# A change to a kernel

A Trainium2 kernel in raw Bass. Each change is traced through the code before it is run; then its result is given, and at the end why.

## The inputs

From the reference program:

~~~python
D_MODEL = 1024
BATCH = 1
SEQ = 512
DEPTH = 2
CTX_LEN = 256
GRID_W = 64
N_MIXERS = 4
GROUP_W = D_MODEL // N_MIXERS
D_MIX = GROUP_W * N_MIXERS
HEAD_DIM = 64
HG_DK = 64
HG_DV = 64
HG_HEADS = GROUP_W // HG_DV
HG_CHUNK = 64
GA_HEADS = GROUP_W // HEAD_DIM
GA_KV = GA_HEADS // 2
DF_V = 64
DF_QK = DF_V // 2
DF_HEADS = GROUP_W // DF_V
WN_HEADS = GROUP_W // HEAD_DIM
WN_KV = WN_HEADS // 2
WINDOW = 128
Q_BLOCK = 128
ROPE_THETA = 10000.0
LN_EPS = 1e-5
RMS_EPS = 1e-6
IN_WIDTHS = (
    HG_HEADS * HG_DK, HG_HEADS * HG_DV, HG_HEADS * HG_DK, HG_HEADS * HG_DK,
    GA_HEADS * HEAD_DIM, GA_KV * HEAD_DIM, GA_KV * HEAD_DIM,
    DF_HEADS * 2 * DF_QK, DF_HEADS * 2 * DF_QK, DF_HEADS * DF_V,
    WN_HEADS * HEAD_DIM, WN_KV * HEAD_DIM, WN_KV * HEAD_DIM,
    D_MIX,
)
IN_WIDTH = sum(IN_WIDTHS)
SPLIT_AT = tuple(int(v) for v in np.cumsum(IN_WIDTHS)[:-1])
DEPTH_2 = 1
MIX_W = D_MODEL // N_MIXERS
N_Q_HEADS = MIX_W // HEAD_DIM
N_KV_HEADS = 2
GMLP_GROUPS = 4
def setup_inputs(seed=0):
    out = dict(first_inputs(seed))
    for name, value in second_inputs(seed + 1).items():
        if name != "x":
            out[name + "_2"] = value
    return out
def setup_inputs(seed=0):
    import zlib
    import numpy as np
    out = dict(_drawn_inputs(seed))
    spreads = {}
    factors = {'ctx': 2.81,
     'b_ada': 4.551,
     'hg_lb_logits': 8.0,
     'hg_norm_g': 23.847,
     'ga_q_norm_g': 27.336,
     'ga_k_norm_g': 26.377,
     'df_lambda': 5.825,
     'df_subln_g': 35.593,
     'wn_sink': 64.0}
    for name, (base, spread) in spreads.items():
        noise = np.random.default_rng([zlib.crc32(name.encode()), seed]).standard_normal(out[name].shape)
        drawn = base * np.exp(spread * noise) if base else spread * noise
        out[name] = __import__('jax').numpy.asarray(drawn.astype(out[name].dtype))
    for name, factor in factors.items():
        out[name] = (out[name] * factor).astype(out[name].dtype)
    return out
~~~

## The kernel

This version passes the check below. Parts that the changes do not touch are left out, as marked.

~~~python
import math
from contextlib import ExitStack
import numpy as np
import concourse.bass as bass
from concourse import mybir
from concourse.alu_op_type import AluOpType as ALU
F32 = mybir.dt.float32
U8 = mybir.dt.uint8
I32 = mybir.dt.int32
F32R = mybir.dt.float32r
ACT = mybir.ActivationFunctionType
AX = mybir.AxisListType.X
P = 128
D = 1024
KT = D // P
SEQ, CTX = 512, 256
TOK = SEQ + CTX
LT, CT = SEQ // P, CTX // P
TT = LT + CT
DEPTH = 2
GRID_W = 64
HD = 64
DQ = 32
NH, NKV = 4, 2
IN_W = 3840
C_AQ, C_AI, C_FF, C_FB, C_B, C_C, C_CV, C_D, C_G = 0, 256, 512, 768, 1024, 1536, 2048, 2304, 2816
N_CMP, CMP_LEN, CMP_STRIDE, CMP_HID = 31, 32, 16, 128
# ... lines 28 to 31 left out
RMS_EPS, LN_EPS = 1e-6, 1e-5
# ... lines 33 to 39 stand in the diff
FM2 = (768, 896, 1548, 1804, 1676, 1932, 2316, 2572, 2444, 2700, 2060, 2188)
N1, N2, BS, CB, CW, SW, BG = 0, 8, 16, 20, 22, 84, 90
BRANCHES = ("cmp", "sel", "win")
# ... lines 43 to 47 left out
class Steps:
    def __init__(self, sem):
        self.sem, self.count, self.value, self.counted = sem, 0, {}, False
# ... lines 51 to 57 left out
    def at(self, *name):
        assert name in self.value or not self.counted, name
        return self.sem, self.value.get(name, 1)
    def now(self):
        return self.sem, self.count
class Loads:
    def __init__(self, sem):
        self.sem, self.count, self.value, self.counted = sem, 0, {}, False
# ... lines 66 to 72 left out
    def at(self, *name):
        assert name in self.value or not self.counted, name
        return self.sem, self.value.get(name, 1)
    def now(self):
        return self.sem, self.count
class Weights:
    def __init__(self, slots, sems):
        self.slots, self.sems = slots, sems
        self.source, self.dims, self.place, self.split = [], [], {}, []
    def add(self, key, source, dims, split=False):
        self.place[key] = len(self.source)
        self.source.append(source)
        self.dims.append(dims)
        self.split.append(split)
# ... lines 87 to 89 left out
    def view(self, *key):
        return self.view_of(self.place[key])
    def landed(self, *key):
        n = self.place[key]
        return self.sems[n % N_SLOTS], 16 * (n // N_SLOTS + 1)
    def number(self, *key):
        return self.place[key]
def alongside(main, n_main, filler, n_filler):
    done = 0
    for i, _ in enumerate(main):
        while done * n_main < (i + 1) * n_filler:
            if next(filler, None) is None:
                break
            done += 1
    for _ in filler:
        pass
def run(stream):
    for _ in stream:
# ... lines 108 to 113 left out
    return ap.rearrange("p (n s h) -> p n s h", s=2, h=h)
# ... lines 115 to 124 stand in the diff
    def wide(key, w, k):
        ring.add(key, w[k * P:(k + 1) * P, :].rearrange("p (k n) -> p k n", k=1), (1, D), True)
    for n in range(4):
        rows(("ada", 0, n), a["w_ada"][0], 512 * n, 512)
    for l in range(DEPTH):
        w = a["w_in"][l]
        for t in range(2):
# ... lines 132 to 142 stand in the diff
        if l < DEPTH - 1:
            for l_, n in later_ada(l):
                rows(("ada", l_, n), a["w_ada"][l_], 512 * n, 512)
# ... lines 146 to 166 left out
def build(nc, a, out):
    ctx = ExitStack()
    with ctx:
# ... lines 170 to 189 stand in the diff
                if len(dims) == 3:
                    return ap.rearrange("p (a b c) -> p a b c", a=dims[0], b=dims[1])
                return ap
            def cut_at(self, at, *dims):
                self.at = at
# ... lines 195 to 205 stand in the diff
        level_mask = tile("level_mask", [7, P], U8)
        cos64, sin64 = tile("cos64", [LT, HD]), tile("sin64", [LT, HD])
# ... lines 208 to 212 left out
        ada_t = tile("ada_t", [DEPTH, 24, 2])
# ... lines 214 to 223 left out
        def bank(b):
            return psum[:, b, :]
        slots = [R_RING.cut(SLOT) for _ in range(N_SLOTS)]
        ring = Weights(slots, [sem(f"weights_{i}") for i in range(N_SLOTS)])
        list_weights(ring, a)
        stage = R_TMP.cut(P)
# ... lines 230 to 238 stand in the diff
        gain_b = R_TMP.cut(384)
        t_small = R_TMP.cut(3, 24)
        stage_x = [base[:, R_WORK.start + i * D:R_WORK.start + (i + 1) * D] for i in range(TT)]
# ... lines 242 to 251 stand in the diff
        queries_t, heads_t = R_V.cut_at(0, 2, 256), R_V.cut(2, 256)
        o_bcd = R_WORK.cut_at(R_WORK.size - TT * D, TT * 768).rearrange("p (m n) -> p m n", m=TT)
# ... lines 254 to 310 left out
        def steps(name):
            every_steps.append(Steps(sem(name)))
            return every_steps[-1]
        def loads(name):
            every_steps.append(Loads(sem(name)))
# ... lines 316 to 319 left out
        stage_ended = steps("stage_ended")
        mm_done, turn_done = steps("products_by_pe"), steps("transposes_by_pe")
        scan_mm, att_mm = steps("scan_products_by_pe"), steps("attention_products_by_pe")
# ... lines 323 to 328 stand in the diff
        lam_act, lam_dve = steps("lambda_by_act"), steps("lambda_by_dve")
        pad_pool = steps("pads_cleared_by_pool")
        qt_act, ot_act = steps("queries_turned_by_act"), steps("heads_read_by_act")
# ... lines 332 to 345 left out
        hi_act, lo_dve = steps("high_parts_by_act"), steps("low_parts_by_dve")
        xhi_act, xlo_dve = steps("data_high_by_act"), steps("data_low_by_dve")
# ... lines 348 to 351 left out
        def last_q_of(l):
            return TT if l < DEPTH - 1 else LT
        def hg_tiles(l):
            spans = [(0, SEQ), (SEQ, TOK)]
            out_ = [("q", s, t0, t1) for s, (t0, t1) in enumerate(spans[0:2 if l < DEPTH - 1 else 1])]
            return out_ + [(name, s, t0, t1) for name in ("f", "b") for s, (t0, t1) in enumerate(spans)]
# ... lines 358 to 369 left out
        def state_terms(l, j):
            terms = [(e_s[FIRST_STATE % 2][:, 0, j * P:(j + 1) * P], states[:, STATE_AT["pair"] + (j ^ 1), :])]
            if j < LT:
                terms.append((e_s[(FIRST_STATE + 1) % 2][:, 0, j * P:(j + 1) * P], states[:, STATE_AT["half"] + (1 - j // 2), :]))
                for d in range(2):
                    terms.append((e_q[:, d, j * P:(j + 1) * P], states[:, STATE_AT["context"] + d, :]))
# ... lines 376 to 381 stand in the diff
        def raw_turn(l, tag, m):
            return {"b": 0, "c": TT, "d": 2 * TT}[tag] + m
        def raw_user(l, n):
            tag = "bcd"[n // TT]
# ... lines 386 to 392 stand in the diff
                return rows_dve.at("k", tag, l, m)
# ... lines 394 to 506 left out
        def tensor_program(pe):
# ... lines 508 to 546 left out
            def product_tile(tag, l, m, b, lhs, kt, last, c0, c1, first):
                for k in range(kt):
                    if first and k % 2 == 0:
                        pe.wait_ge(*ring.landed(tag, l, k // 2))
                    mm = pe.matmul(bank(b)[:, c0:c1], lhs[:, k, m * P:(m + 1) * P], ring.view(tag, l, k // 2)[:, k % 2, c0:c1],
                                   start=k == 0, stop=k == kt - 1)
                    if last and k % 2:
# ... lines 554 to 559 stand in the diff
                        pe.wait_ge(*ring.landed(tag, l, k // 2))
                    mm = pe.matmul(bank(b), lhs[:, k, m * P:(m + 1) * P], ring.view(tag, l, k // 2)[:, k % 2, :], start=k == 0, stop=k == KT - 1)
                    if last and k % 2:
                        mm.then_inc(mm_done(("weights", ring.number(tag, l, k // 2))), 1)
                    if k == KT - 1 and not last:
                        mm.then_inc(mm_done(("tile", tag, l, m)), 1)
                    if k % 2:
                        yield True
# ... lines 568 to 578 stand in the diff
            def scan(l, t):
                banks = scan_banks(l)
                def level_mm(level, keys, queries, evacuated):
                    for g in range(0, scan_groups(l), 2):
# ... lines 583 to 585 left out
                        for j in range(lo_tile, hi_tile):
                            for hh in range(2):
                                rows, cols = slice(64 * hh, 64 * hh + 64), slice(j * P, (j + 1) * P)
# ... lines 589 to 650 left out
            def turn_keys(l, tag, m):
                n_q, n_k, d, _ = HEADS[tag]
# ... lines 653 to 658 left out
            def stream(l, t):
                tiles = stream_tiles(t)
                for p, (tag, m) in enumerate(tiles):
# ... lines 662 to 668 stand in the diff
                    yield True
                for tag, m in tiles[-2:]:
                    turn_keys(l, tag, m)
            def gate_and_ada(l):
# ... lines 673 to 678 stand in the diff
                    yield from ada(later_ada(l))
# ... lines 680 to 691 left out
            def scores(l, k):
# ... lines 693 to 698 left out
                lo, hi = columns(kind, m)
# ... lines 700 to 782 left out
            def layer_end(l):
                last_q = last_q_of(l)
# ... lines 785 to 807 left out
                if l < DEPTH - 1:
                    pe.wait_ge(*tail_dve.at("z", l, last_q - 1))
                    modulate(l + 1, last_q - 1, z[:, last_q - 1, :])
            def layer(l):
                for t in range(2):
# ... lines 813 to 819 stand in the diff
                layer_end(l)
# ... lines 821 to 829 left out
            def feature_mm(i, b):
                open_bank(b)
                pe.wait_ge(*ring.landed("fm", i))
# ... lines 833 to 927 left out
            def product_3(dst, hi, lo, x_hi_, x_lo_, first, last):
                pe.matmul(dst, lo, x_hi_, start=first, stop=False)
                pe.matmul(dst, hi, x_lo_, start=False, stop=False)
                return pe.matmul(dst, hi, x_hi_, start=False, stop=last)
# ... lines 932 to 1013 left out
        def scalar_program(act):
            def copy(dst, src):
                return act.activation(dst, src, ACT.Copy)
# ... lines 1017 to 1019 left out
            def ada(parts_):
                for p, (l, n) in enumerate(parts_):
                    if (l, n) == (0, 4):
                        act.wait_ge(*rows_pool.at("q", "d", 0, TT - 1))
                    act.wait_ge(*mm_done.at("weights", ring.number("ada", l, n, KT // 2 - 1)))
                    if p >= 2:
                        act.wait_ge(*turn_done.at("ada", *parts_[p - 2]))
                    copy(raw[n % 2], bank(0)).then_inc(ada_act(("row", l, n)), 1)
                    yield True
# ... lines 1029 to 1043 stand in the diff
                act.wait_ge(*scan_dve.at("inputs", l, t))
                act.activation(f_s[:], f_s[:], ACT.Ln).then_inc(scan_act(("ln", l, t)), 1)
            def scan(l, t):
# ... lines 1047 to 1066 left out
                def read_states(use, n, first):
                    act.wait_ge(*scan_mm.at("state", l, t, *use))
                    for hh in range(2):
                        rows, cols = slice(64 * hh, 64 * hh + 64), slice(64 * hh, 64 * hh + 64)
                        x = copy(states[rows, first:first + n, cols], bank(banks[("state",) + use])[rows, 0:n * P].rearrange("p (j n) -> p j n", n=P)[:, :, cols])
                    x.then_inc(scan_act(("state", l, t) + use), 1)
                for g in range(scan_groups(l)):
                    lo_tile, hi_tile = group_tiles(g)
                    act.wait_ge(*scan_mm.at("level", l, t, -1, g))
                    copy(att[:, g % 2, lo_tile:hi_tile, :],
                         bank(banks["level", -1, g])[:, 0:(hi_tile - lo_tile) * P].rearrange("p (j n) -> p j n", n=P)).then_inc(scan_act(("base", l, t, g)), 1)
# ... lines 1078 to 1080 left out
                for level in range(FIRST_STATE + 1):
# ... lines 1082 to 1087 stand in the diff
                    yield True
                act.wait_ge(*scan_dve.at("update", l, t, N_LEVELS - 1))
                act.activation(e_q, f_s[:, :, 0:SEQ], ACT.Exp)
                act.activation(e_k, r_s[:, :, SEQ:TOK], ACT.Exp).then_inc(scan_act(("e context", l, t)), 1)
# ... lines 1092 to 1096 left out
                read_rows(("context",), 2 * CT, ROWS_AT["context"])
                read_states(("half",), 2, STATE_AT["half"])
# ... lines 1099 to 1104 stand in the diff
                yield True
            def turn_keys(l, tag, m):
                n_q, n_k, d, _ = HEADS[tag]
# ... lines 1108 to 1111 left out
                    keys_act(("k", tag, l, m)), 1)
# ... lines 1113 to 1118 stand in the diff
                    act.wait_ge(*product_ready(tag, l, m, TT - 1))
                    if tag in ("ai", "cv"):
                        copy((v_a if tag == "ai" else v_c)[:, m, :], ps[:, 0:256]).then_inc(rows_act(("row", tag, l, m)), 1)
                    else:
                        n_q, n_k, d, _ = HEADS[tag]
                        n = (n_q + n_k) * d
                        c0 = 0 if m < last_q_of(l) else n_q * d
# ... lines 1126 to 1211 left out
            def layer_end(l):
                last_q = last_q_of(l)
# ... lines 1214 to 1222 left out
                for m in range(last_q):
                    if m + 2 < last_q:
                        turn_y(l, m + 2)
                        if m + 3 < last_q:
                            gate_y(l, m + 3)
# ... lines 1228 to 1233 stand in the diff
                for t in range(2):
# ... lines 1235 to 1241 stand in the diff
                layer_end(l)
                stage_end(5 + 4 * l)
            def rms_turned(which, gain_at):
# ... lines 1245 to 1252 left out
                for m in range(LT):
                    act.wait_ge(*turn_done.at("xn", which, m, 0))
                    for j in range(4):
                        y = act.activation(xn_t[:, j, m * P:(m + 1) * P], bank(4 + (2 * m) % 4)[:, j * P:(j + 1) * P], ACT.Copy,
                                           scale=cols_b[:, gain_at + j:gain_at + j + 1])
# ... lines 1258 to 1372 left out
            def hidden_layer():
# ... lines 1374 to 1386 left out
                for f in range(-1, FT):
                    if f >= 0:
                        split_weights(SPLIT_MLP, FT + f + 1)
                    if f + 1 < FT:
                        act.wait_ge(*mlp_dve.at("hid", f + 1))
                        if f + 1 >= 2:
                            act.wait_ge(*mm_done.at("read", ("mlp2", f - 1)))
                        copy(hid_pairs[(f + 1) % 2][0], hid[:, f + 1, :]).then_inc(xhi_act(("hid", f + 1)), 1)
# ... lines 1395 to 1402 left out
            run(ada([(0, n) for n in range(4)]))
# ... lines 1404 to 1409 stand in the diff
            block_2_inputs()
# ... lines 1411 to 1417 left out
        def vector_program(dve):
# ... lines 1419 to 1421 left out
            def rstd(v, scale, eps, r, tmp, job, name=None):
                dve.tensor_scalar(v, v, scale, eps, ALU.mult, ALU.add).then_inc(job(), 1)
# ... lines 1424 to 1436 left out
            def ada(parts_):
                for l, n in parts_:
                    yield True
                    dve.wait_ge(*turn_done.at("ada", l, n))
                    bias = cols_a[:, 24 + 24 * l + 4 * n:24 + 24 * l + 4 * n + 4]
# ... lines 1442 to 1444 left out
                    dve.tensor_tensor(sums, sums, bc(bias, 2, [P, 4, 2]), ALU.add).then_inc(ada_dve(("sum", l, n)), 1)
                    if n == 3:
                        dve.wait_ge(*ada_dve.now())
                        dve.tensor_scalar(ada_t[:, l, 8:16, :], ada_t[:, l, 8:16, :], 1.0, None, ALU.add).then_inc(ada_dve(("scale", l)), 1)
# ... lines 1449 to 1464 stand in the diff
                        continue
                    d, k = (0, kf_s) if name == "f" else (1, kb_s)
                    dve.tensor_scalar(f_s[:, d, t0:t1], f_s[:, d, t0:t1], lb1m[:, l, d, t:t + 1], lb[:, l, d, t:t + 1], ALU.mult, ALU.add).then_inc(scan_dve(), 1)
                    dve.wait_ge(*scan_dve.now())
                    dve.tensor_scalar(k[:, t0:t1], f_s[:, d, t0:t1], -1.0, 1.0, ALU.mult, ALU.add).then_inc(scan_dve(), 1)
                    names = [("inputs", l, t)] if (name, s) == ("b", 1) else []
                    dve.tensor_scalar(f_s[:, d, t0:t1], f_s[:, d, t0:t1], LOG_FLOOR, None, ALU.max).then_inc(scan_dve(*names), 1)
            def scan(l, t):
                banks = scan_banks(l)
                nq = TOK if l < DEPTH - 1 else SEQ
                def decays(level):
                    h, n = 1 << level, TOK if level < 8 else SEQ
                    E = e_s[level % 2]
                    sf, sb = halves(f_s[:, 0, 0:n], h), halves(f_s[:, 1, 0:n], h)
                    rf, rb = halves(r_s[:, 0, 0:n], h), halves(r_s[:, 1, 0:n], h)
                    ek = halves(E[:, 1, 0:n], h)
                    w, m = n // (2 * h), min(n, nq)
                    dve.wait_ge(*scan_act.at("e", l, t, level))
                    dve.tensor_tensor(rf[:, :, 0], rf[:, :, 0], sf[:, :, 1, h - 1:h].to_broadcast([P, w, h]), ALU.add).then_inc(scan_dve(), 1)
                    dve.tensor_tensor(rb[:, :, 1], rb[:, :, 1], sb[:, :, 0, 0:1].to_broadcast([P, w, h]), ALU.add).then_inc(scan_dve(), 1)
                    dve.wait_ge(*scan_dve.now())
                    dve.tensor_tensor(sf[:, :, 1], sf[:, :, 1], sf[:, :, 0, h - 1:h].to_broadcast([P, w, h]), ALU.add).then_inc(scan_dve(), 1)
                    dve.tensor_tensor(sb[:, :, 0], sb[:, :, 0], sb[:, :, 1, 0:1].to_broadcast([P, w, h]), ALU.add).then_inc(scan_dve(("update", l, t, level)), 1)
                    dve.tensor_tensor(E[:, 0, 0:m], E[:, 0, 0:m], q_s[:, 0:m], ALU.mult).then_inc(scan_dve(), 1)
                    dve.tensor_tensor(ek[:, :, 0], ek[:, :, 0], halves(kf_s[:, 0:n], h)[:, :, 0], ALU.mult).then_inc(scan_dve(), 1)
                    dve.tensor_tensor(ek[:, :, 1], ek[:, :, 1], halves(kb_s[:, 0:n], h)[:, :, 1], ALU.mult).then_inc(scan_dve(("e", l, t, level)), 1)
                dve.wait_ge(*scan_dve.now())
                dve.tensor_tensor(e_s[1][:, 1, 0:nq], kf_s[:, 0:nq], kb_s[:, 0:nq], ALU.add).then_inc(scan_dve(("k", l, t)), 1)
                yield True
                decays(0)
                yield True
                for level in range(N_LEVELS):
                    if level < N_LEVELS - 1:
                        decays(level + 1)
                    for g in range(scan_groups(l) if level < FIRST_STATE else 0):
                        lo_tile, hi_tile = group_tiles(g)
                        n = hi_tile - lo_tile
                        dve.wait_ge(*scan_mm.at("level", l, t, level, g))
                        if level == 0:
                            dve.wait_ge(*scan_act.at("base", l, t, g))
                        else:
                            dve.wait_ge(*scan_dve.at("level", l, t, level - 1, g))
                        dve.copy_predicated(att[:, g % 2, lo_tile:hi_tile, :], bc(level_mask[:, level, :], 1, [P, n, P]),
                                            bank(banks["level", level, g])[:, 0:n * P].rearrange("p (j n) -> p j n", n=P)).then_inc(scan_dve(("level", l, t, level, g)), 1)
                    yield True
                dve.wait_ge(*scan_act.at("e context", l, t))
                dve.tensor_tensor(e_k[:, 0, :], e_k[:, 0, :], kf_s[:, SEQ:TOK], ALU.mult).then_inc(scan_dve(), 1)
                dve.tensor_tensor(e_k[:, 1, :], e_k[:, 1, :], kb_s[:, SEQ:TOK], ALU.mult).then_inc(scan_dve(), 1)
                dve.tensor_tensor(e_q, e_q, bc(q_s[:, 0:SEQ], 1, [P, 2, SEQ]), ALU.mult).then_inc(scan_dve(("context", l, t)), 1)
                yield True
                yield True
                yield True
            def head_rows(l, tag, m):
# ... lines 1518 to 1542 left out
                if m < LT:
# ... lines 1544 to 1554 left out
                    dve.wait_ge(*job.now())
# ... lines 1556 to 1567 stand in the diff
            def settle(l, k):
                kind, m, e = attention_steps(l)[k]
                col = stats[:, 8 * (k % 40):8 * (k % 40) + 8]
                lo, hi = columns(kind, m)
                w = weights_of(l, k)
                dve.wait_ge(*soft_act.at("p", l, k, 1))
                if kind == "c":
# ... lines 1575 to 1579 left out
                    dve.scalar_tensor_tensor(w[:, 0, lo:hi], w[:, 1, lo:hi], col[:, 5:6], w[:, 0, lo:hi], ALU.mult, ALU.add).then_inc(soft_dve(("w", l, k)), 1)
# ... lines 1581 to 1591 left out
            def row_max(l, k):
                kind, m, e = attention_steps(l)[k]
                col = stats[:, 8 * (k % 40):8 * (k % 40) + 8]
                lo, hi = columns(kind, m)
# ... lines 1596 to 1706 left out
            def layer_end(l):
# ... lines 1708 to 1721 left out
                for n in range(2):
                    for m in range(last_q):
# ... lines 1724 to 1729 left out
                        dve.tensor_tensor(zz, bank(m % 4), gate_bc[:, 0 if m < LT else 1, 512 * n:512 * n + 512], ALU.mult).then_inc(tail_dve(("read", l, n, m)), 1)
                        dve.wait_ge(*tail_dve.now())
                        dve.scalar_tensor_tensor(zz, xs[:, m, 512 * n:512 * n + 512], ALPHA, zz, ALU.mult, ALU.add).then_inc(tail_dve(), 1)
                        dve.wait_ge(*tail_dve.now())
                        dve.bn_stats(st[:, 6 * n:6 * n + 6], zz).then_inc(tail_dve(), 1)
                        if n == 1:
# ... lines 1736 to 1739 left out
                            dve.tensor_scalar(z[:, m, :], z[:, m, :], st[:, 12:13], st[:, 14:15], ALU.subtract, ALU.mult).then_inc(tail_dve(), 1)
                            dve.wait_ge(*tail_dve.now())
# ... lines 1742 to 1747 stand in the diff
                            turn_y(l, m + 2)
# ... lines 1749 to 1755 stand in the diff
                dve.tensor_scalar(neg_sinks[:], sinks[:], -1.0, None, ALU.mult).then_inc(lam_dve(), 1)
# ... lines 1757 to 1760 left out
                dve.tensor_tensor(lam[:, 4:5], lam[:, 3:4], lam[:, 2:3], ALU.subtract).then_inc(lam_dve(), 1)
                dve.wait_ge(*lam_dve.now())
                dve.tensor_scalar(lam[:, 5:6], lam[:, 4:5], -lam_init, None, ALU.add).then_inc(lam_dve(("lam", l)), 1)
                for t in range(2):
# ... lines 1765 to 1771 stand in the diff
                layer_end(l)
# ... lines 1773 to 1843 left out
                        dve.tensor_tensor(z_pad[:, c, CONV_K - 1:], z_pad[:, c, CONV_K - 1:], ca, ALU.mult).then_inc(fm_dve(("gated", i)), 1)
# ... lines 1845 to 1847 left out
                        dve.tensor_tensor(s_pad[:, c, SCONV_K - 1:], s_pad[:, c, SCONV_K - 1:], ps, ALU.mult).then_inc(fm_dve(("gated", i), ("read", i)), 1)
# ... lines 1849 to 1948 left out
            def hidden_layer():
# ... lines 1950 to 1957 left out
                for f in range(-1, FT):
                    if f >= 0:
                        split_weights(SPLIT_MLP, FT + f + 1)
                    if f + 1 < FT:
                        hi, lo = hid_pairs[(f + 1) % 2]
                        split_data(hi, lo, hid[:, f + 1, :], "hid", f + 1)
                for m in range(LT):
                    for half in range(2):
                        cols = slice(half * 512, half * 512 + 512)
# ... lines 1967 to 1976 left out
            dve.tensor_tensor(sm[:, 1, :], lg[:, 0, :], sm[:, 0, :], ALU.subtract).then_inc(setup_dve(), 1)
            dve.tensor_tensor(sm[:, 2, :], lg[:, 1, :], sm[:, 0, :], ALU.subtract).then_inc(setup_dve(("shifted",)), 1)
            dve.wait_ge(*setup_act.at("exp"))
            dve.tensor_tensor(sm[:, 3, :], sm[:, 1, :], sm[:, 2, :], ALU.add).then_inc(setup_dve(), 1)
# ... lines 1981 to 1986 left out
            dve.tensor_scalar(lb1m[:], lb[:], -1.0, 1.0, ALU.mult, ALU.add).then_inc(setup_dve(("lb",)), 1)
# ... lines 1988 to 1994 stand in the diff
            block_2_inputs()
# ... lines 1996 to 2132 left out
    last = np.arange(N_CMP) * CMP_STRIDE + CMP_LEN - 1
# ... lines 2134 to 2153 left out
~~~

## The check

Each version is built for the chip and then run in the instruction-level simulator with its race detector on. The run must end, and the outputs must be finite and agree with the reference within bounds. A version can fail by a data race, a semaphore race, a deadlock, NaN or inf, wrong values, a read of memory that it has not written, or a refusal by the build. The simulator fills memory that was never written with NaN and refuses most reads of bytes that still belong to an earlier tile. The race detector takes semaphore waits and drains, with what follows from them, as order. Queue order serves between TensorE's matmuls and transposes, except in the row-tile case below; on another engine it does not order a compute instruction's write after an earlier compute instruction's read, whatever the distance. It also counts as data races, when nothing orders them, two engines on one PSUM bank and 32-partition quadrant, reads included; two matmuls from different row tiles of one tiling mode into one bank and quadrant; and two Pool instructions in which different Q7 cores both read or both write the same 16 partitions, the cores being counted from each operand's start partition. A wait on an engine's compute instruction covers its earlier compute instructions. Most reads of SBUF or PSUM bytes last written under another tensor's name are refused, padding included.

## Change 1, to the kernel above

~~~diff
--- before.py
+++ after.py
@@ -33,7 +33,7 @@
 ALPHA = (2.0 * DEPTH) ** 0.25
 SLOT = 1024
 N_SLOTS = 6
-ARENA = 50632
+ARENA, ARENA_G, ARENA_TMP = 41728, 6144, 2760
 LOG_FLOOR = 1e-19
 N_LEVELS = 9
 FIRST_STATE = 7
@@ -115,10 +115,10 @@
 def later_ada(l):
     return [(l, 4), (l, 5)] + [(l + 1, n) for n in range(6)]
 def list_weights(ring, a):
-    def rows(key, w, c0, n):
+    def rows(key, w, c0, n, per=2):
         v = w.rearrange("(k p) n -> p k n", p=P)
-        for i in range(KT // 2):
-            ring.add(key + (i,), v[:, 2 * i:2 * i + 2, c0:c0 + n], (2, n))
+        for i in range(KT // per):
+            ring.add(key + (i,), v[:, per * i:per * i + per, c0:c0 + n], (per, n))
     def cols(key, w, c0, split=False):
         v = w.rearrange("(k p) n -> p k n", p=P)
         ring.add(key, v[:, :, c0:c0 + P], (KT, P), split)
@@ -132,11 +132,11 @@
             for name, c in (("q", C_AQ), ("f", C_FF), ("b", C_FB)):
                 cols(("hg", l, t, name), w, c + P * t)
             if t == 0:
-                rows(("ai", l), w, C_AI, 256)
+                rows(("ai", l), w, C_AI, 256, 4)
                 rows(("b", l), w, C_B, 512)
                 rows(("c", l), w, C_C, 512)
             else:
-                rows(("cv", l), w, C_CV, 256)
+                rows(("cv", l), w, C_CV, 256, 4)
                 rows(("d", l), w, C_D, 512)
         rows(("g0", l), w, C_G, 512)
         rows(("g1", l), w, C_G + 512, 512)
@@ -170,20 +170,22 @@
         def sem(name):
             return ctx.enter_context(nc.semaphore(name))
         base = ctx.enter_context(nc.sbuf_tensor("arena", [P, ARENA], F32))
-        arena_at = nc.sbuf_base - 4 * ARENA
+        base_g = ctx.enter_context(nc.sbuf_tensor("arena_g", [P, ARENA_G], F32))
+        base_tmp = ctx.enter_context(nc.sbuf_tensor("arena_tmp", [P, ARENA_TMP], F32))
+        arena_at = nc.sbuf_base - 4 * (ARENA + ARENA_G + ARENA_TMP)
         def part(start, n):
             return nc.alloc_sbuf_tensor_at(f"part_{start}_{n}", [P, n], F32R, offset=arena_at + 4 * start)[:]
         def parts(start, count, n):
             return [part(start + i * n, n) for i in range(count)]
         class Region:
-            def __init__(self, start, size):
-                self.start, self.size, self.at = start, size, 0
+            def __init__(self, start, size, tensor, first):
+                self.start, self.size, self.at, self.tensor, self.first = start, size, 0, tensor, first
             def reset(self):
                 self.at = 0
             def cut(self, *dims):
                 n = int(np.prod(dims))
                 assert self.at + n <= self.size, (self.at, n, self.size)
-                ap = base[:, self.start + self.at:self.start + self.at + n]
+                ap = self.tensor[:, self.first + self.at:self.first + self.at + n]
                 self.at += n
                 if len(dims) == 2:
                     return ap.rearrange("p (a b) -> p a b", a=dims[0])
@@ -195,11 +197,12 @@
                 return self.cut(*dims)
         at = 0
         regions = []
-        for size in (6144, 17152, 4608, 6144, 7680, N_SLOTS * SLOT, 2760):
-            regions.append(Region(at, size))
+        for size in (6144, 17152, 4608, 7680, N_SLOTS * SLOT):
+            regions.append(Region(at, size, base, at))
             at += size
         assert at == ARENA, at
-        R_HT, R_WORK, R_V, R_G, R_QK, R_RING, R_TMP = regions
+        R_HT, R_WORK, R_V, R_QK, R_RING = regions
+        R_G, R_TMP = Region(ARENA, ARENA_G, base_g, 0), Region(ARENA + ARENA_G, ARENA_TMP, base_tmp, 0)
         def tile(name, shape, dt=F32):
             return ctx.enter_context(nc.sbuf_tensor(name, [P] + shape, dt))
         ident = tile("ident", [P])
@@ -230,9 +233,12 @@
         levels_wide = base[:, R_QK.start:R_QK.start + 7 * P].rearrange("p (l n) -> p l n", l=7)
         h_t = R_HT.cut(KT, TOK)
         gated = R_G.cut(TT, D)
-        q_b, q_c, q_d = R_QK.cut(TT, 256), R_QK.cut(TT, 256), R_QK.cut(TT, 256)
-        k_b, k_c, k_d = R_QK.cut(1, TOK), R_QK.cut(2, TOK), R_QK.cut(1, TOK)
-        v_a, v_b, v_c, v_d = R_V.cut(TT, 256), R_V.cut(TT, P), R_V.cut(TT, 256), R_V.cut(TT, P)
+        q_b, q_c, k_b, k_c = R_QK.cut(TT, 256), R_QK.cut(TT, 256), R_QK.cut(1, TOK), R_QK.cut(2, TOK)
+        q_d_at = R_QK.start + R_QK.at
+        q_d, k_d = R_QK.cut(TT, 256), R_QK.cut(1, TOK)
+        v_a, v_b = R_V.cut(TT, 256), R_V.cut(TT, P)
+        v_c_at = R_V.start + R_V.at
+        v_c, v_d = R_V.cut(TT, 256), R_V.cut(TT, P)
         R_TMP.reset()
         raw = [R_TMP.cut(512), R_TMP.cut(512)]
         t_cos, t_sin = R_TMP.cut(512), R_TMP.cut(512)
@@ -242,10 +248,23 @@
         f_s, r_s = R_WORK.cut(2, TOK), R_WORK.cut(2, TOK)
         e_s = [R_WORK.cut(2, TOK), R_WORK.cut(2, TOK)]
         att = R_WORK.cut(2, TT, P)
-        key_rows, states = R_WORK.cut(TT + LT + 2 * CT, P), R_WORK.cut(TT + 4, P)
+        states = R_WORK.cut(TT + 4, P)
+        key_rows_at = R_WORK.start + R_WORK.at
+        key_rows = R_WORK.cut(TT + LT + 2 * CT, P)
         e_q, e_k = R_WORK.cut(2, SEQ), R_WORK.cut(2, CTX)
-        R_WORK.cut(2 * TT * SEQ + 2 * CT * CTX - (4 * TT + LT + 2 * CT + 4) * P - 2 * TOK)
-        q_s, kf_s, kb_s, o_a = R_WORK.cut(TOK), R_WORK.cut(TOK), R_WORK.cut(TOK), R_WORK.cut(TT, 256)
+        free_at = R_WORK.start + R_WORK.at
+        R_WORK.cut(SLOT)
+        q_s, kf_s, kb_s = R_WORK.cut(TOK), R_WORK.cut(TOK), R_WORK.cut(TOK)
+        o_a_at = R_WORK.start + R_WORK.at
+        o_a = R_WORK.cut(TT, 256)
+        h_hi = part(R_HT.start, KT * TOK).rearrange("p (k t) -> p k t", k=KT)
+        h_lo = part(R_G.start, KT * TOK).rearrange("p (m k n) -> p m k n", m=TT, k=KT)
+        h_rows = gated.rearrange("p m (k n) -> p m k n", k=KT)
+        ring_lo = [part(R_RING.start + i * SLOT, SLOT) for i in range(N_SLOTS)]
+        hi_slots = {"free": part(free_at, SLOT), "o": part(o_a_at, SLOT),
+                    "q0": part(q_d_at, SLOT), "q1": part(q_d_at + SLOT, SLOT),
+                    "v0": part(v_c_at, SLOT), "v1": part(v_c_at + SLOT, SLOT),
+                    "s0": part(key_rows_at, SLOT), "s1": part(key_rows_at + SLOT, SLOT), "s2": part(key_rows_at + 2 * SLOT, SLOT)}
         R_WORK.reset()
         prob = R_WORK.cut(3, 2, TOK)
         prob_t = R_WORK.cut(8, TOK)
@@ -323,6 +342,7 @@
         setup_act, setup_dve = steps("setup_by_act"), steps("setup_by_dve")
         ada_act, ada_dve = steps("ada_rows_by_act"), steps("ada_columns_by_dve")
         h_act, h_dve = steps("modulated_by_act"), steps("modulated_by_dve")
+        whole_dve = steps("data_made_whole_by_dve")
         rows_act, rows_dve, rows_pool = steps("rows_read_by_act"), steps("heads_by_dve"), steps("context_queries_by_pool")
         keys_act = steps("keys_turned_by_act")
         scan_act, scan_dve, scan_pool = steps("scan_by_act"), steps("scan_by_dve"), steps("scan_cleared_by_pool")
@@ -376,6 +396,24 @@
             return terms
         def stream_tiles(t):
             return [(tag, m) for tag in (("ai", "b", "c") if t == 0 else ("cv", "d")) for m in range(TT)]
+        def input_blocks(l, t):
+            names = (("ai", 2), ("b", 4), ("c", 4)) if t == 0 else (("cv", 2), ("d", 4))
+            return [("hg", l, t, name) for name in "qfb"] + [(name, l, i) for name, n in names for i in range(n)]
+        HI_PLACES = (("free", "o", "v0", "v1", "q0", "q1", "free", "o", "v0", "v1", "q0", "q1", "v0"),
+                     ("free", "q0", "q1", "s0", "s1", "s2", "free", "s0", "s1"))
+        SPLIT_BEFORE = ({1: (6,), 2: (7,), 3: (8,), 6: (9, 10), 12: (11, 12)}, {1: (5,), 2: (6,), 6: (7, 8)})
+        SPLIT_WITH = (5, 4)
+        def block_before(l, t, j):
+            place = HI_PLACES[t][j]
+            earlier = [input_blocks(l, t)[i] for i in range(j) if HI_PLACES[t][i] == place]
+            if t == 1 and j == 0:
+                earlier = [input_blocks(l, 0)[i] for i in range(13) if HI_PLACES[0][i] == place]
+            return earlier[-1] if earlier else None
+        def input_parts(key):
+            n = ring.number(*key)
+            t = 1 if key[0] in ("cv", "d") or key[0] == "hg" and key[2] == 1 else 0
+            hi = hi_slots[HI_PLACES[t][input_blocks(key[1], t).index(key)]]
+            return [ap.rearrange("p (k n) -> p k n", k=ring.dims[n][0]) for ap in (hi, ring_lo[n % N_SLOTS])]
         HEADS = {"b": (NH, NKV, HD, True), "c": (8, 8, DQ, False), "d": (NH, NKV, HD, False)}
         WIDTH = {"ai": 256, "b": 512, "c": 512, "cv": 256, "d": 512, "g0": 512, "g1": 512, "out0": 512, "out1": 512,
                  "gmlp": 512, "q": 256, "kv": 512, "ng": P}
@@ -386,7 +424,7 @@
             return l, tag, n % TT
         def product_ready(tag, l, m, last):
             if m == last:
-                return mm_done.at("weights", ring.number(tag, l, KT // 2 - 1))
+                return mm_done.at("weights", ring.number(tag, l, 1 if tag in ("ai", "cv") else KT // 2 - 1))
             return mm_done.at("tile", tag, l, m)
         def keys_ready(tag, l, m):
             if m < LT or HEADS[tag][3]:
@@ -554,6 +592,21 @@
                         mm.then_inc(mm_done(("weights", ring.number(tag, l, k // 2))), 1)
                 if not last:
                     mm.then_inc(mm_done(("tile", tag, l, m)), 1)
+            def product_of_parts(tag, l, m, b, last, c0, c1, first):
+                per = SLOT // WIDTH[tag]
+                for k in range(KT):
+                    key = (tag, l, k // per)
+                    hi, lo = input_parts(key)
+                    if first and k % per == 0:
+                        pe.wait_ge(*lo_dve.at(key))
+                    x_hi_, w_hi, w_lo = h_hi[:, k, m * P:(m + 1) * P], hi[:, k % per, c0:c1], lo[:, k % per, c0:c1]
+                    pe.matmul(bank(b)[:, c0:c1], h_lo[:, m, k, :], w_hi, start=k == 0, stop=False)
+                    pe.matmul(bank(b)[:, c0:c1], x_hi_, w_lo, start=False, stop=False)
+                    mm = pe.matmul(bank(b)[:, c0:c1], x_hi_, w_hi, start=False, stop=k == KT - 1)
+                    if last and k % per == per - 1:
+                        mm.then_inc(mm_done(("weights", ring.number(*key))), 1)
+                if not last:
+                    mm.then_inc(mm_done(("tile", tag, l, m)), 1)
             def product_pieces(tag, l, m, b, lhs, last, first):
                 for k in range(KT):
                     if first and k % 2 == 0:
@@ -568,11 +621,12 @@
             def scan_inputs(l, t):
                 for name, s, t0, t1 in hg_tiles(l):
                     if s == 0:
-                        pe.wait_ge(*ring.landed("hg", l, t, name))
+                        pe.wait_ge(*lo_dve.at(("hg", l, t, name)))
                     last = (name, s) not in [(x[0], x[1] - 1) for x in hg_tiles(l)]
                     open_bank(s)
+                    hi, lo = input_parts(("hg", l, t, name))
                     for k in range(KT):
-                        mm = pe.matmul(bank(s)[:, 0:t1 - t0], ring.view("hg", l, t, name)[:, k, :], h_t[:, k, t0:t1], start=k == 0, stop=k == KT - 1)
+                        mm = product_3(bank(s)[:, 0:t1 - t0], hi[:, k, :], lo[:, k, :], h_hi[:, k, t0:t1], h_lo[:, t0 // P:t1 // P, k, :], k == 0, k == KT - 1)
                     names = [("hg", l, t, name, s)] + ([("weights", ring.number("hg", l, t, name))] if last else [])
                     mm.then_inc(mm_done(*names), 1)
                     bank_free(s, [scan_dve.at("q", l, t, s) if name == "q" else scan_act.at(name, l, t, s)])
@@ -662,7 +716,7 @@
                     b = m % 2
                     open_bank(b)
                     c0 = 256 if tag in HEADS and m >= last_q_of(l) else 0
-                    product_tile(tag, l, m, b, h_t, KT, m == TT - 1, c0, WIDTH[tag], m == 0)
+                    product_of_parts(tag, l, m, b, m == TT - 1, c0, WIDTH[tag], m == 0)
                     bank_free(b, [rows_act.at("row", tag, l, m)])
                     if p >= 2 and tiles[p - 2][0] in HEADS:
                         turn_keys(l, *tiles[p - 2])
@@ -673,6 +727,8 @@
                 for tag in ("g0", "g1"):
                     for m in range(last_q_of(l)):
                         open_bank(0)
+                        if tag == "g0":
+                            pe.wait_ge(*whole_dve.at("h", l, m))
                         yield from product_pieces(tag, l, m, 0, h_t, m == last_q_of(l) - 1, m == 0)
                         bank_free(0, [gate_act.at("row", tag, l, m)])
                 if l < DEPTH - 1:
@@ -813,7 +869,8 @@
                     scan_inputs(l, t)
                     beside = stream(l, t)
                     next(beside)
-                    alongside(scan(l, t), 14, beside, 20 if t == 0 else 13)
+                    next(beside)
+                    alongside(scan(l, t), 14 if t == 0 else 9, beside, 18 if t == 0 else 11)
                     stage_end(2 + 4 * l + t)
                 alongside(attend(l), len(attention_steps(l)) + 4, gate_and_ada(l), 8 * last_q_of(l) + (16 if l < DEPTH - 1 else 0))
                 stage_end(4 + 4 * l)
@@ -1029,15 +1086,27 @@
                     yield True
             def modulate(l, m):
                 act.wait_ge(*turn_done.at("x", l, m, 0))
+                v, b = 0 if m < LT else 1, 4 + (2 * m) % 4
+                for j in range(4):
+                    x = act.activation(h_rows[:, m, j, :], bank(b)[:, j * P:(j + 1) * P], ACT.Identity,
+                                       bias=ada_t[:, l, j, v:v + 1], scale=ada_t[:, l, 8 + j, v:v + 1])
+                x.then_inc(h_act(("h", l, m)), 1)
+            def split_rows(l, m):
                 if l > 0:
                     act.wait_ge(*product_ready("out1", l - 1, m, last_q_of(l - 1) - 1))
-                v, b = 0 if m < LT else 1, 4 + (2 * m) % 4
-                for j in range(4):
-                    x = act.activation(h_t[:, j, m * P:(m + 1) * P], bank(b)[:, j * P:(j + 1) * P], ACT.Identity,
-                                       bias=ada_t[:, l, j, v:v + 1], scale=ada_t[:, l, 8 + j, v:v + 1])
-                x.then_inc(h_act(("h", l, m)), 1)
+                act.wait_ge(*h_act.at("h", l, m))
+                act.wait_ge(*h_dve.at("h", l, m))
+                copy(h_hi[:, :, m * P:(m + 1) * P], h_rows[:, m]).then_inc(xhi_act(("h", l, m)), 1)
+            def split_input(l, t, j):
+                key = input_blocks(l, t)[j]
+                act.wait_ge(*ring.landed(*key))
+                if block_before(l, t, j) is not None:
+                    act.wait_ge(*mm_done.at("weights", ring.number(*block_before(l, t, j))))
+                copy(input_parts(key)[0], ring.view(*key)).then_inc(hi_act((key,)), 1)
             def scan_inputs(l, t):
-                for name, s, t0, t1 in hg_tiles(l):
+                for n, (name, s, t0, t1) in enumerate(hg_tiles(l)):
+                    if n < SPLIT_WITH[t]:
+                        split_input(l, t, n + 1)
                     act.wait_ge(*mm_done.at("hg", l, t, name, s))
                     dst = q_s[:, t0:t1] if name == "q" else f_s[:, 0 if name == "f" else 1, t0:t1]
                     act.activation(dst, bank(s)[:, 0:t1 - t0], ACT.Sigmoid).then_inc(scan_act((name, l, t, s)), 1)
@@ -1082,6 +1151,8 @@
                     exps(level + 1)
                     if level == FIRST_STATE:
                         act.wait_ge(*scan_pool.at("states", l, t))
+                        if t == 1:
+                            act.wait_ge(*mm_done.at("weights", ring.number("d", l, KT // 2 - 1)))
                         for g in range(scan_groups(l) // 2):
                             lo_tile, hi_tile = group_tiles(2 * g)
                             read_rows(("pair", g), hi_tile - lo_tile, ROWS_AT["pair"] + lo_tile)
@@ -1099,6 +1170,8 @@
                 yield True
                 read_states(("context",), 2, STATE_AT["context"])
                 yield True
+                if t == 0:
+                    act.wait_ge(*mm_done.at("weights", ring.number("b", l, 2)))
                 for j in range(last_q_of(l)):
                     act.wait_ge(*scan_mm.at("o", l, t, j))
                     copy(o_a[:, j, t * P:(t + 1) * P], bank(banks["o", j])[:, 0:P]).then_inc(scan_act(("o", l, t, j)), 1)
@@ -1113,6 +1186,8 @@
             def stream(l, t):
                 tiles = stream_tiles(t)
                 for p, (tag, m) in enumerate(tiles):
+                    for j in SPLIT_BEFORE[t].get(p, ()):
+                        split_input(l, t, j)
                     if p >= 2 and tiles[p - 2][0] in HEADS:
                         turn_keys(l, *tiles[p - 2])
                     ps = bank(m % 2)
@@ -1228,6 +1303,8 @@
                 if l < DEPTH - 1:
                     for m in range(last_q):
                         modulate(l + 1, m)
+                        split_rows(l + 1, m)
+                    split_input(l + 1, 0, 0)
             def layer(l):
                 act.wait_ge(*lam_dve.at("sums", l))
                 act.activation(lam[:, 2:4], lam[:, 0:2], ACT.Exp).then_inc(lam_act(("exp", l)), 1)
@@ -1235,7 +1312,10 @@
                     scan_inputs(l, t)
                     beside = stream(l, t)
                     next(beside)
-                    alongside(scan(l, t), 14, beside, 20 if t == 0 else 13)
+                    next(beside)
+                    alongside(scan(l, t), 14 if t == 0 else 9, beside, 18 if t == 0 else 11)
+                    if t == 0:
+                        split_input(l, 1, 0)
                     stage_end(2 + 4 * l + t)
                 alongside(attend(l), len(attention_steps(l)) + 4, gate_and_ada(l), 8 * last_q_of(l) + (16 if l < DEPTH - 1 else 0))
                 stage_end(4 + 4 * l)
@@ -1404,6 +1484,8 @@
             act.wait_ge(*ada_dve.at("scale", 0))
             for m in range(TT):
                 modulate(0, m)
+                split_rows(0, m)
+            split_input(0, 0, 0)
             stage_end(1)
             layer(0)
             layer(1)
@@ -1449,16 +1531,27 @@
                     yield True
             def modulate(l, m):
                 dve.wait_ge(*turn_done.at("x", l, m, 1))
-                if l > 0:
-                    dve.wait_ge(*product_ready("out1", l - 1, m, last_q_of(l - 1) - 1))
                 v, b = 0 if m < LT else 1, 4 + (2 * m + 1) % 4
                 for j in range(4):
                     k = 4 + j
-                    x = dve.tensor_scalar(h_t[:, k, m * P:(m + 1) * P], bank(b)[:, j * P:(j + 1) * P], ada_t[:, l, 8 + k, v:v + 1], ada_t[:, l, k, v:v + 1], ALU.mult, ALU.add)
+                    x = dve.tensor_scalar(h_rows[:, m, k, :], bank(b)[:, j * P:(j + 1) * P], ada_t[:, l, 8 + k, v:v + 1], ada_t[:, l, k, v:v + 1], ALU.mult, ALU.add)
                 x.then_inc(h_dve(("h", l, m)), 1)
+            def split_rows(l, m):
+                dve.wait_ge(*xhi_act.at("h", l, m))
+                dve.tensor_tensor(h_lo[:, m], h_rows[:, m], h_hi[:, :, m * P:(m + 1) * P].bitcast(F32), ALU.subtract).then_inc(xlo_dve(("h", l, m)), 1)
+            def whole_rows(l, m):
+                cols = slice(m * P, (m + 1) * P)
+                dve.tensor_tensor(h_t[:, :, cols], h_hi[:, :, cols].bitcast(F32), h_lo[:, m].bitcast(F32), ALU.add).then_inc(whole_dve(("h", l, m)), 1)
+            def split_input(l, t, j):
+                key = input_blocks(l, t)[j]
+                hi, lo = input_parts(key)
+                dve.wait_ge(*hi_act.at(key))
+                dve.tensor_tensor(lo, ring.view(*key), hi.bitcast(F32), ALU.subtract).then_inc(lo_dve((key,)), 1)
             def scan_inputs(l, t):
                 tiles = hg_tiles(l)
-                for name, s, t0, t1 in tiles:
+                for n, (name, s, t0, t1) in enumerate(tiles):
+                    if n < SPLIT_WITH[t]:
+                        split_input(l, t, n + 1)
                     dve.wait_ge(*scan_act.at(name, l, t, s))
                     if name == "q":
                         dve.tensor_tensor(q_s[:, t0:t1], q_s[:, t0:t1], bank(s)[:, 0:t1 - t0], ALU.mult).then_inc(scan_dve(("q", l, t, s)), 1)
@@ -1556,12 +1649,17 @@
                     dve.tensor_tensor(placed(tag, q_dst), in_groups(t_cos[:, 0:nq]), in_groups(t_sin[:, 0:nq]), ALU.add).then_inc(job(), 1)
                     dve.tensor_tensor(r[:, nq:n], t_cos[:, nq:n], t_sin[:, nq:n], ALU.add).then_inc(job(("k", tag, l, m)), 1)
             def stream(l, t):
-                for tag, m in stream_tiles(t):
+                for p, (tag, m) in enumerate(stream_tiles(t)):
+                    for j in SPLIT_BEFORE[t].get(p, ()):
+                        split_input(l, t, j)
                     if tag in HEADS:
                         head_rows(l, tag, m)
                     yield True
             def gate_and_ada(l):
-                for _ in range(8 * last_q_of(l)):
+                whole_rows(l, 0)
+                for i in range(8 * last_q_of(l)):
+                    if i % 4 == 0 and i // 4 + 1 < last_q_of(l):
+                        whole_rows(l, i // 4 + 1)
                     yield True
                 if l < DEPTH - 1:
                     yield from ada(later_ada(l))
@@ -1742,6 +1840,8 @@
                             dve.tensor_tensor(z[:, m, :], z[:, m, :], ln_g, ALU.mult).then_inc(tail_dve(), 1)
                             dve.wait_ge(*tail_dve.now())
                             dve.tensor_tensor(z[:, m, :], z[:, m, :], ln_b, ALU.add).then_inc(tail_dve(("z", l, m)), 1)
+                            if l < DEPTH - 1 and m >= 2:
+                                split_rows(l + 1, m - 2)
                             if l < DEPTH - 1 and m >= 1:
                                 modulate(l + 1, m - 1)
                         elif m + 2 < last_q:
@@ -1749,7 +1849,10 @@
                             if m + 3 < last_q:
                                 gate_y(l, m + 3)
                 if l < DEPTH - 1:
+                    split_rows(l + 1, last_q - 2)
                     modulate(l + 1, last_q - 1)
+                    split_rows(l + 1, last_q - 1)
+                    split_input(l + 1, 0, 0)
             def layer(l):
                 lam_init = 0.8 - 0.6 * math.exp(-0.3 * l)
                 dve.wait_ge(*gains.at("all", l))
@@ -1765,7 +1868,10 @@
                     scan_inputs(l, t)
                     beside = stream(l, t)
                     next(beside)
-                    alongside(scan(l, t), 14, beside, 20 if t == 0 else 13)
+                    next(beside)
+                    alongside(scan(l, t), 14 if t == 0 else 9, beside, 18 if t == 0 else 11)
+                    if t == 0:
+                        split_input(l, 1, 0)
                     stage_end(2 + 4 * l + t)
                 alongside(attend(l), len(attention_steps(l)) + 4, gate_and_ada(l), 8 * last_q_of(l) + (16 if l < DEPTH - 1 else 0))
                 stage_end(4 + 4 * l)
@@ -1988,7 +2094,11 @@
             run(ada([(0, n) for n in range(4)]))
             dve.wait_ge(*ada_dve.now())
             for m in range(TT):
+                if m >= 1:
+                    split_rows(0, m - 1)
                 modulate(0, m)
+            split_rows(0, TT - 1)
+            split_input(0, 0, 0)
             stage_end(1)
             layer(0)
             layer(1)
~~~

### Trace

1. The diff, hunk by hunk.
 - `ARENA` becomes three tensors: arena (41728), arena_g (6144), arena_tmp (2760). `Region` gains `tensor, first`.
 - `rows` gains `per`; ai and cv become two ring blocks of (4, 256).
 - q_d/k_d, v_c/v_d and states/key_rows are re-cut. `h_hi` overlays R_HT, `h_lo` and `h_rows` overlay R_G, `ring_lo` overlays the ring slots, and `hi_slots` names nine 1024-word places.
 - New semaphore `whole_dve`; new tables `HI_PLACES`, `SPLIT_BEFORE`, `SPLIT_WITH`; `product_ready` takes index 1 for ai/cv.
 - TensorE: `product_of_parts`, three-product `scan_inputs`, a wait on `whole_dve`, two `next(beside)`, and 9 steps with 11 fillers at t=1.
 - ScalarE and VectorE: `modulate` now writes `h_rows`; `split_rows`, `split_input` and `whole_rows` are added, and ScalarE gets waits before key_rows and o_a.

2. Layout. 6144+17152+4608+7680+6144 = 41728, so the assert holds. The three tensors total 50632, so no space is added. All three byte sizes (166912, 24576, 11040) divide by 32, so `arena_at` is right if allocation pads to 32 bytes, and R_G.start = 41728 addresses arena_g. R_WORK: f_s, r_s, e_s end at 6144; att at 7680; states at 8960; key_rows at 10752; e_q at 11776; e_k at 12288; free at 13312; q_s, kf_s, kb_s at 15616; o_a at 17152. The old filler was 7168-4608-1536 = 1024, so the total is unchanged. R_QK: q_d at 5376, k_d at 6912, end 7680. Slots q0/q1 end at 7424 and v0/v1 at R_V+4352; both fit.

3. Does the in-place split of rows lose data? ScalarE copies h_rows[m] to `h_hi` after `h_act.at("h", l, m)` and `h_dve.at("h", l, m)`. VectorE waits `xhi_act.at("h", l, m)` and then writes `h_lo[:, m]` from `h_rows[:, m]`. Both are 1024 words at R_G + 1024m in order (k, n), so the instruction is elementwise in place. TensorE reads the part names; VectorE reads `.bitcast(F32)` of the same parts. Names agree.

4. Removed wait: `product_ready("out1", ...)` left `modulate`. The write now goes to gated row m, not h_t. It follows `turn_done.at("x", l, m, ·)`, which follows z of m, hence the out products of m and the turn that read gated row m. The h_t bytes are overwritten only in ScalarE's `split_rows`, where the wait reappears. VectorE writes only h_lo there.
 Cycle between the two? VectorE at m: z(m), split m-2, modulate m-1. ScalarE: modulate m, then split m, waiting for h_dve m. Split m-2 on VectorE needs h_dve m-2, issued one trip earlier. After the loop come split 4, modulate 5, split 5. No cycle.

5. Ring slots. `lo` occupies the same slot as `ring.view`. ScalarE waits `ring.landed`, VectorE waits `hi_act.at(key)`, TensorE waits `lo_dve.at(key)`, and the last reader raises ("weights", n). The next load under the arena name is ordered by that count. Names are consistent: `hi_act((key,))` against `at(key)`.

6. High places at t=0: blocks 0..12 are q, f, b, ai0, ai1, b0..b3, c0..c3. Blocks 0..5 take six distinct places. p=1: block 6 (free) waits hg q. p=2: block 7 (o) waits hg f. p=3: block 8 (v0) waits hg b. p=6: blocks 9 and 10 wait ai0 and ai1, finished at p=5. p=12: block 11 (q1) waits b0 and block 12 (v0) waits b3, both finished at p=11. Each needed ring slot n-6 is freed by the same or earlier products. TensorE's p=5 and p=11 do not need ScalarE's p=6 or p=12, so no hang. `hg_tiles` has 6 entries for l=0 and 5 for l=1, so `SPLIT_WITH` 5 is reached in both.

7. t=1: free, q0, q1, s0, s1, s2, free, s0, s1. Block 0 waits on b1 through `block_before`. Blocks 1 and 2 overwrite c1 and c2 without a wait, but ScalarE has already waited for c's last tile, which covers earlier TensorE work. s0..s2 (8960..12032) overlay key_rows, e_q and part of e_k. ScalarE's earlier waits on `scan_mm.at("o", l, t, j)` cover their t=0 reads. Before t=1 rewrites key_rows it waits on `ring.number("d", l, KT // 2 - 1)`, and e_q/e_k follow on ScalarE after that. v_c, q_d, k_d are written after hg and c products are done. o_a is guarded by ("b", l, 2), which is block 7.

8. Does the wait on d hang ScalarE? It sits in level 7, before that level's yield. VectorE's scan has 14 chunks with level L at chunk L+2. The ScalarE lines just before its level loop are left out; the same two leading yields put level 7 at chunk 9. Two `next` calls consume p=0 and p=1. With 9 and 11, after chunk 8 `done` reaches 11: ten yields bring p=2..11 and the eleventh call ends the stream with its trailing `turn_keys`. All d tiles are therefore issued before chunk 9. With only one leading yield this would stall; the printed VectorE count speaks for two.

9. `whole_rows`. VectorE rewrites h_t[m] from h_hi and h_lo after the stream, whose head rows depend on the d products, so TensorE's h_hi reads are over. Gate results overwrite row m of R_G only after g0 of m, which waits `whole_dve.at("h", l, m)`. VectorE issues row m+1 at i=4m while TensorE needs it at i=4(m+1). Row 0 goes out at the first filler call and `whole_rows` has no wait of its own. Layer 1 makes only LT rows whole, and g0 reads only those.

10. Free slot in `layer_end`: words 12288..13312 overlap o_bcd from 12544. ScalarE writes it after the last `modulate`, itself after every out product, so o_bcd has been consumed. Places for xs and z are in left-out lines; the later splits come after `stage_end`, whose body is also left out.

11. Operands. `h_lo[:, t0 // P:t1 // P, k, :]` is a stepped moving operand of 512 or 256 columns, partitions in dim 0, with a 2-D output of the same count; one output bank of at most 512 fp32, as the Trainium skill's PSUM page requires. Whether the builder demands equal rank is not visible. Each group has one start (k=0, first product) and one stop. ScalarE and VectorE write 4-byte SBUF parts, which is legal.

12. Remaining: layer 1 context tiles of b, c and d use columns 256:512 in both products and copy. With `per`=4, weights are raised at k=3 and k=7, so block 1 is the last, matching `product_ready`. Layer 1 writes 4×256 words of o_a, exactly the o slot, after its guard.

13. Weighing: no printed line yields a fault. The riskiest new access is the s slots over key_rows, e_q and e_k, closed by the wait on the last d block and the 9/11 pacing. Residual risk lies in left-out uses of R_G or R_TMP through `base`, and in the ScalarE yields. The forecast is a pass.

Verdict before the run: it passes the check (chance of passing: 71 in 100).

### Result

The version passed the check. It also gave the right result on a Trainium2 chip.

## Why change 1 passed

A near version read memory that it had not written, or went out of bounds:

~~~text
RuntimeError: Attempt to read data for sbuf tensor arena (id: 6) accessed memory that's potentially conflicting with
  - part_0_6144_49 (line 175, 
~~~

From that version to this one (the hunks that bear on the fault; 5 others are left out):

~~~diff
--- before.py
+++ after.py
@@ -257,5 +260,4 @@
         h_hi = part(R_HT.start, KT * TOK).rearrange("p (k t) -> p k t", k=KT)
         h_lo = part(R_G.start, KT * TOK).rearrange("p (m k n) -> p m k n", m=TT, k=KT)
-        h_lo_tiles = [ap.rearrange("p (k n) -> p k n", k=KT) for ap in parts(R_G.start, TT, D)]
         h_rows = gated.rearrange("p m (k n) -> p m k n", k=KT)
         ring_lo = [part(R_RING.start + i * SLOT, SLOT) for i in range(N_SLOTS)]
@@ -1537,8 +1539,8 @@
             def split_rows(l, m):
                 dve.wait_ge(*xhi_act.at("h", l, m))
-                dve.tensor_tensor(h_lo_tiles[m], h_rows[:, m], h_t[:, :, m * P:(m + 1) * P], ALU.subtract).then_inc(xlo_dve(("h", l, m)), 1)
+                dve.tensor_tensor(h_lo[:, m], h_rows[:, m], h_hi[:, :, m * P:(m + 1) * P].bitcast(F32), ALU.subtract).then_inc(xlo_dve(("h", l, m)), 1)
             def whole_rows(l, m):
                 cols = slice(m * P, (m + 1) * P)
-                dve.tensor_tensor(h_t[:, :, cols], h_t[:, :, cols], h_rows[:, m], ALU.add).then_inc(whole_dve(("h", l, m)), 1)
+                dve.tensor_tensor(h_t[:, :, cols], h_hi[:, :, cols].bitcast(F32), h_lo[:, m].bitcast(F32), ALU.add).then_inc(whole_dve(("h", l, m)), 1)
             def split_input(l, t, j):
                 key = input_blocks(l, t)[j]
~~~

The easiest place to break is naming. `h_hi` and `h_t` share R_HT, `h_lo` and `h_rows` share R_G, and the check refuses most reads of bytes last written under another tensor's name; that rule comes from the check and the message.

ScalarE's `copy(h_hi[...], h_rows[:, m])` writes R_HT as `part_0_6144`. The near version then subtracted `h_t[:, :, m * P:(m + 1) * P]`, the same bytes read as arena. The message names exactly arena against `part_0_6144_49`; it names no reading instruction, so `split_rows` is the likely one. This version reads `h_hi[...].bitcast(F32)`, which keeps the part's name.

The same edit covers two later reads. The near `whole_rows` read `h_t` and `h_rows[:, m]` after both had been rewritten under part names; now it reads `h_hi` and `h_lo[:, m].bitcast(F32)` and writes `h_t` back under arena for the g0 and g1 products. The near `h_lo_tiles` gave the low rows names other than the `h_lo` that TensorE reads; now `h_lo[:, m]` is written and read under one name. That these two would also have been refused is not run.

Order holds too: `split_rows` on VectorE waits `xhi_act.at("h", l, m)` before overwriting the row that ScalarE copied.

The trace in hindsight. The forecast was right. Step 3 decided it, by the bitcast reads of the parts; step 9 covered the order of `whole_rows`.

Step 10 is false at "overlap o_bcd from 12544": `R_WORK.size - TT * D` is 17152 - 6144 = 11008, and `o_bcd` ends at 15616, so the free slot lies wholly inside it. Step 8 is false at "`done` reaches 11": on TensorE and VectorE the eleventh call returns None and breaks before `done += 1`, so `done` stays 10. All d tiles are still issued. Its "With only one leading yield this would stall" is false too: by `done * n_main < (i + 1) * n_filler` with 9 and 11, ten calls are made by the end of chunk 7, and they bring p=2..11, so a level 7 at chunk 8 would also come after every d tile.

Step 8 guessed ScalarE's leading yields and step 10 left `xs` and `z` open; both rest on left-out lines. The run showed no stall or refusal there, and settles the operand-rank doubt of step 11.

To carry over. When high and low parts of a buffer are laid over it under new tensor names, check that each later read uses the name of the last write, with a bitcast for the dtype, until the old name is written again.
